# Two-layer trunk with sliding-window and stick-breaking attention and squared-ReLU MLPs

A Trainium2 kernel in Tile, and a series of changes to it. Each change is traced through the code, then its result is given.

The kernel keeps the residual stream transposed in `xT` and feeds TensorE with values split into a high and a low part, in `xg`, `attnT`, `h` and the weight tiles. `WeightStream` loads weights by DMA into three `wraw` buffers and splits them into five `wsplit` tiles, and `W.next()` hands out one unit of `UK` = 4 weight tiles. TensorE, ScalarE and VectorE issue in the order in which the code is written, and waits are added for every read that the code places after a write. Attention and scaling work is put into the queue `side` by `plan`; each `between()`, called after the products of one `kt`, first takes one entry off the queue and then runs its stages. Projections accumulate in one-bank PSUM tiles of 512 fp32 columns, with the two partial sums in columns `:S` and `S:`, or with every product in `:S` where `one` is set.

## The reference

~~~python
import math
import jax, jax.numpy as jnp
from jax import lax
import numpy as np
D_MODEL = 2048
BATCH = 1
SEQ = 256
DEPTH = 2
HEAD_DIM = 64
N_HEADS_A = D_MODEL // HEAD_DIM
N_KV_A = N_HEADS_A // 8
GROUP_A = N_HEADS_A // N_KV_A
N_HEADS_B = D_MODEL // HEAD_DIM
WINDOW = 128
BLOCK = 128
D_FF = 4 * D_MODEL
N_MIXERS = 2
N_A_LAYERS = (DEPTH + 1) // 2
N_B_LAYERS = DEPTH // 2
RMS_EPS = 1e-5
kernel_name = "hybrid_swa_sink_alibi_stickbreaking_sqrelu"
def rmsnorm(x, gain):
    xf = x.astype(jnp.float32)
    y = xf * lax.rsqrt(jnp.mean(xf * xf, axis=-1, keepdims=True) + RMS_EPS)
    return (y * gain.astype(jnp.float32)).astype(x.dtype)
def alibi_slopes(n_heads):
    return jnp.power(2.0, -8.0 * (jnp.arange(n_heads, dtype=jnp.float32) + 1.0) / n_heads)
def sliding_window_sink_attention(xn, w_qkv, w_o, sinks):
    b, s, _ = xn.shape
    nb = s // BLOCK
    qkv = xn @ w_qkv
    q_w, k_w = N_HEADS_A * HEAD_DIM, N_KV_A * HEAD_DIM
    q = qkv[..., :q_w].reshape(b, nb, BLOCK, N_KV_A, GROUP_A, HEAD_DIM)
    k = qkv[..., q_w:q_w + k_w].reshape(b, nb, BLOCK, N_KV_A, HEAD_DIM)
    v = qkv[..., q_w + k_w:].reshape(b, nb, BLOCK, N_KV_A, HEAD_DIM)
    pad = ((0, 0), (1, 0), (0, 0), (0, 0), (0, 0))
    k_win = jnp.concatenate([jnp.pad(k, pad)[:, :-1], k], axis=2)
    v_win = jnp.concatenate([jnp.pad(v, pad)[:, :-1], v], axis=2)
    scale = 1.0 / math.sqrt(HEAD_DIM)
    scores = jnp.einsum('bnqhgd,bnkhd->bnhgqk', q, k_win).astype(jnp.float32) * scale
    dist = (jnp.arange(BLOCK)[:, None] + BLOCK) - jnp.arange(2 * BLOCK)[None, :]
    key_abs = (jnp.arange(nb)[:, None] - 1) * BLOCK + jnp.arange(2 * BLOCK)[None, :]
    valid = ((dist >= 0) & (dist < WINDOW))[None, :, :] & (key_abs >= 0)[:, None, :]
    slopes = alibi_slopes(N_HEADS_A).reshape(N_KV_A, GROUP_A)
    scores = scores - slopes[None, None, :, :, None, None] * dist.astype(jnp.float32)
    scores = jnp.where(valid[None, :, None, None], scores, -jnp.inf)
    sink = sinks.astype(jnp.float32).reshape(N_KV_A, GROUP_A)[None, None, :, :, None, None]
    m = jnp.maximum(jnp.max(scores, axis=-1, keepdims=True), sink)
    p = jnp.exp(scores - m)
    p = p / (jnp.sum(p, axis=-1, keepdims=True) + jnp.exp(sink - m))
    out = jnp.einsum('bnhgqk,bnkhd->bnqhgd', p.astype(v.dtype), v_win)
    return out.reshape(b, s, N_HEADS_A * HEAD_DIM) @ w_o
def stick_breaking_attention(xn, w_qkv, w_o):
    b, s, _ = xn.shape
    nb = s // BLOCK
    qkv = xn @ w_qkv
    w = N_HEADS_B * HEAD_DIM
    q = qkv[..., :w].reshape(b, nb, BLOCK, N_HEADS_B, HEAD_DIM)
    k = qkv[..., w:2 * w].reshape(b, s, N_HEADS_B, HEAD_DIM)
    v = qkv[..., 2 * w:].reshape(b, s, N_HEADS_B, HEAD_DIM)
    q_blocks = jnp.moveaxis(q, 1, 0)
    starts = jnp.arange(nb, dtype=jnp.int32) * BLOCK
    scale = 1.0 / math.sqrt(HEAD_DIM)
    key_pos = jnp.arange(s, dtype=jnp.int32)
    def one_block(args):
        qb, start = args
        z = jnp.einsum('bqhd,bkhd->bhqk', qb, k).astype(jnp.float32) * scale
        t = start + jnp.arange(BLOCK, dtype=jnp.int32)
        before = (key_pos[None, :] < t[:, None])[None, None]
        log_beta = jax.nn.log_sigmoid(z)
        log_1m_beta = jnp.where(before, jax.nn.log_sigmoid(-z), 0.0)
        suffix = lax.cumsum(log_1m_beta, axis=3, reverse=True) - log_1m_beta
        a = jnp.where(before, jnp.exp(log_beta + suffix), 0.0)
        return jnp.einsum('bhqk,bkhd->bqhd', a.astype(v.dtype), v)
    out = lax.map(one_block, (q_blocks, starts))
    out = jnp.moveaxis(out, 0, 1).reshape(b, s, N_HEADS_B * HEAD_DIM)
    return out @ w_o
def squared_relu_mlp(xn, w_in, w_out):
    h = jax.nn.relu(xn @ w_in)
    return (h * h) @ w_out
def setup_inputs(seed: int = 0) -> dict:
    key = jax.random.key(seed)
    ks = jax.random.split(key, 12)
    d = D_MODEL
    qkv_a = (N_HEADS_A + 2 * N_KV_A) * HEAD_DIM
    qkv_b = 3 * N_HEADS_B * HEAD_DIM
    x = jax.random.normal(ks[0], (BATCH, SEQ, d), jnp.float32)
    a_w_qkv = jax.random.normal(ks[1], (N_A_LAYERS, d, qkv_a), jnp.float32) * d ** -0.5
    a_w_o = jax.random.normal(ks[2], (N_A_LAYERS, N_HEADS_A * HEAD_DIM, d), jnp.float32) * (N_HEADS_A * HEAD_DIM) ** -0.5
    a_sinks = jax.random.normal(ks[3], (N_A_LAYERS, N_HEADS_A), jnp.float32) * 0.5
    b_w_qkv = jax.random.normal(ks[4], (N_B_LAYERS, d, qkv_b), jnp.float32) * d ** -0.5
    b_w_o = jax.random.normal(ks[5], (N_B_LAYERS, N_HEADS_B * HEAD_DIM, d), jnp.float32) * (N_HEADS_B * HEAD_DIM) ** -0.5
    norm_mix = 1.0 + 0.02 * jax.random.normal(ks[6], (DEPTH, d), jnp.float32)
    norm_mlp = 1.0 + 0.02 * jax.random.normal(ks[7], (DEPTH, d), jnp.float32)
    mlp_w_in = jax.random.normal(ks[8], (DEPTH, d, D_FF), jnp.float32) * d ** -0.5
    mlp_w_out = jax.random.normal(ks[9], (DEPTH, D_FF, d), jnp.float32) * D_FF ** -0.5
    final_norm = 1.0 + 0.02 * jax.random.normal(ks[10], (d,), jnp.float32)
    return {"x": x, "a_w_qkv": a_w_qkv, "a_w_o": a_w_o, "a_sinks": a_sinks,
            "b_w_qkv": b_w_qkv, "b_w_o": b_w_o, "norm_mix": norm_mix,
            "norm_mlp": norm_mlp, "mlp_w_in": mlp_w_in, "mlp_w_out": mlp_w_out,
            "final_norm": final_norm}
def reference(x, a_w_qkv, a_w_o, a_sinks, b_w_qkv, b_w_o, norm_mix, norm_mlp,
              mlp_w_in, mlp_w_out, final_norm):
    for i in range(DEPTH):
        h = rmsnorm(x, norm_mix[i])
        j = i // N_MIXERS
        if i % N_MIXERS == 0:
            x = x + sliding_window_sink_attention(h, a_w_qkv[j], a_w_o[j], a_sinks[j])
        else:
            x = x + stick_breaking_attention(h, b_w_qkv[j], b_w_o[j])
        h = rmsnorm(x, norm_mlp[i])
        x = x + squared_relu_mlp(h, mlp_w_in[i], mlp_w_out[i])
    return rmsnorm(x, final_norm)
_drawn_inputs = setup_inputs
def setup_inputs(seed=0):
    import zlib
    import numpy as np
    out = dict(_drawn_inputs(seed))
    spreads = {}
    factors = {'norm_mix': 3.948, 'final_norm': 8.187, 'a_sinks': 5.729, 'norm_mlp': 3.301}
    for name, (base, spread) in spreads.items():
        noise = np.random.default_rng([zlib.crc32(name.encode()), seed]).standard_normal(out[name].shape)
        drawn = base * np.exp(spread * noise) if base else spread * noise
        out[name] = __import__('jax').numpy.asarray(drawn.astype(out[name].dtype))
    for name, factor in factors.items():
        out[name] = (out[name] * factor).astype(out[name].dtype)
    return out
~~~

## The kernel

This version passes the check below.

~~~python
import math
from collections import deque
from contextlib import ExitStack
import concourse.bass as bass
import concourse.tile as tile
from concourse import mybir
from concourse.masks import make_identity
from concourse._compat import with_exitstack
F32 = mybir.dt.float32
F32R = mybir.dt.float32r
AF = mybir.ActivationFunctionType
ALU = mybir.AluOpType
AX = mybir.AxisListType
ET = mybir.EngineType
P = 128
S = 256
D = 2048
HD = 64
NH = 32
NKV = 4
DFF = 8192
NDT = D // P
KC = 8
WC = 256
HALF = DFF // 2
EPS = 1e-5
BIG = 1e30
UK = 4
AHEAD = 4
PIECES = 1
RAWS = 3
class WeightStream:
    def __init__(self, nc, pool, specs):
        self.nc, self.pool, self.specs = nc, pool, specs
        self.raws, self.tiles, self.used, self.pieces, self.rest = [], [], 0, 0, None
        self.lead, self.place = 3, 0
    def transfers(self):
        if len(self.raws) < len(self.specs):
            raw = self.pool.tile([P, KC, WC], F32, name="wraw", bufs=RAWS)
            self.raws.append(raw)
            for place, src in self.specs[len(self.raws) - 1]:
                yield self.nc.sync.dma_start(out=place(raw), in_=src)
    def load(self):
        for _ in self.transfers():
            pass
    def split(self):
        nc = self.nc
        unit, piece = divmod(self.pieces, PIECES)
        if unit >= min(self.used + self.lead, len(self.specs) * KC // UK):
            return
        if piece == 0:
            self.tiles.append(self.pool.tile([P, 2, UK, WC], F32R, name="wsplit", bufs=AHEAD + 1))
        n = UK // PIECES
        c, t0 = divmod(unit * UK + piece * n, KC)
        raw, wt = self.raws[c][:, t0 : t0 + n], self.tiles[unit][:, :, piece * n : (piece + 1) * n]
        self.low()
        nc.scalar.copy(out=wt[:, 0], in_=raw)
        self.rest = raw, wt, t0 + n == KC
        self.pieces += 1
    def low(self):
        if self.rest:
            raw, wt, last = self.rest
            self.nc.vector.tensor_tensor(out=wt[:, 1], in0=raw, in1=wt[:, 0].bitcast(F32), op=ALU.subtract)
            self.rest = None
            if last:
                self.load()
    def tick(self):
        if self.place % 2 == 0:
            self.split()
        else:
            self.low()
        self.place += 1
    def next(self):
        self.used += 1
        self.place = 0
        while self.pieces < self.used * PIECES:
            self.split()
        if self.pieces == self.used * PIECES:
            self.low()
        return self.tiles[self.used - 1]
def plain(w, k0, c0):
    src = w[k0 * P : (k0 + KC) * P, c0 : c0 + WC].rearrange("(t p) c -> p t c", p=P)
    return [(lambda raw: raw, src)]
def in_parts(w, k0, c0):
    loads = []
    for t in range(0, KC, UK):
        src = w[(k0 + t) * P : (k0 + t + UK) * P, c0 : c0 + WC].rearrange("(t p) c -> p t c", p=P)
        loads.append((lambda raw, t=t: raw[:, t : t + UK], src))
    return loads
def query_pairs(w, k0, c0, c1):
    loads = []
    for u in range(2):
        for part, c in enumerate((c0, c1)):
            src = w[k0 * P : (k0 + KC) * P, c + u * HD : c + (u + 1) * HD].rearrange("(t p) c -> p t c", p=P)
            o = (2 * u + part) * HD
            loads.append((lambda raw, o=o: raw[:, :, o : o + HD], src))
    return loads
def paired_rows(w, gp, c0):
    loads = []
    for par in range(2):
        r0 = gp * 1024 + par * 512
        src = w[r0 : r0 + 512, c0 : c0 + WC].rearrange("(t d) c -> d t c", d=HD)
        loads.append((lambda raw, par=par: raw[par * HD : (par + 1) * HD], src))
    return loads
@with_exitstack
def trunk_kernel(ctx: ExitStack, tc, x, a_w_qkv, a_w_o, a_sinks, b_w_qkv, b_w_o, norm_mix, norm_mlp,
                 mlp_w_in, mlp_w_out, final_norm, out):
    nc = tc.nc
    x, out = x[0], out[0]
    wqa, woa, wqb, wob = a_w_qkv[0], a_w_o[0], b_w_qkv[0], b_w_o[0]
    halves = (0, KC)
    def columns(w):
        cs = range(0, D, WC)
        return [(k, c) for k in halves for c in cs[:2]] + [(k, c) for c in cs[2:] for k in halves]
    specs = [in_parts(wqa, 0, D), plain(wqa, KC, D)] + [plain(wqa, k, D + WC) for k in halves]
    for gp in range(2):
        for i in range(0, 8, 2):
            c0 = gp * 1024 + i * HD
            specs += [query_pairs(wqa, k, c0, c0 + 512) for k in halves]
    specs += [paired_rows(woa, k // KC, c0) for k, c0 in columns(woa)]
    def mlp_specs(l):
        r = []
        for hf in range(2):
            for c0 in range(hf * HALF, (hf + 1) * HALF, WC):
                r += [plain(mlp_w_in[l], k, c0) for k in halves]
            for c0 in range(0, D, WC):
                r += [plain(mlp_w_out[l], hf * 32 + k, c0) for k in range(0, 32, KC)]
        return r
    specs += mlp_specs(0)
    for c0 in range(0, D, WC):
        for base in (2 * D, D, 0):
            specs += [plain(wqb, k, base + c0) for k in halves]
    specs += [plain(wob, k, c0) for k, c0 in columns(wob)]
    specs += mlp_specs(1)
    const = ctx.enter_context(tc.tile_pool(name="const", bufs=1))
    stat = ctx.enter_context(tc.tile_pool(name="stat", bufs=1))
    wpool = ctx.enter_context(tc.tile_pool(name="wpool", bufs=3))
    psum = ctx.enter_context(tc.tile_pool(name="psum", bufs=1, space=bass.MemoryType.PSUM))
    ctx.enter_context(tc.manual_schedule(engines={ET.PE, ET.Activation, ET.DVE}))
    W = WeightStream(nc, wpool, specs)
    side = deque()
    def between():
        if side:
            for stage in side.popleft():
                stage()
        W.tick()
    def plan(*stages):
        for place, stage in stages:
            while len(side) <= place:
                side.append([])
            side[place].append(stage)
    def drain():
        while side:
            for stage in side.popleft():
                stage()
    def bank(tag, bufs):
        return psum.tile([P, 512], F32, name=tag, bufs=bufs)
    ident = const.tile([P, P], F32, name="ident")
    make_identity(nc, ident)
    ones = const.tile([P, P], F32, name="ones")
    nc.vector.memset(ones, 1.0)
    xT = const.tile([P, NDT, S], F32, name="xT")
    xg = const.tile([P, NDT, 2, S], F32R, name="xg")
    gains = const.tile([P, 5, NDT], F32, name="gains")
    def prep(gain, dts):
        g = [gains[:, gain, dt : dt + 1] for dt in dts]
        for n, dt in enumerate(dts):
            nc.scalar.activation(out=xg[:, dt, 0, :], in_=xT[:, dt, :], func=AF.Copy, scale=g[n])
        for n, dt in enumerate(dts):
            nc.vector.scalar_tensor_tensor(out=xg[:, dt, 1, :], in0=xT[:, dt, :], scalar=g[n],
                                           in1=xg[:, dt, 0, :].bitcast(F32), op0=ALU.mult, op1=ALU.subtract)
    def squares(dts, acc):
        sqs = [stat.tile([P, S], F32, name="sq", tag="ta", bufs=3) if dt else acc for dt in dts]
        def square():
            for sq, dt in zip(sqs, dts):
                nc.scalar.activation(out=sq, in_=xT[:, dt, :], func=AF.Square)
        def add():
            for sq, dt in zip(sqs, dts):
                if dt:
                    nc.vector.tensor_add(out=acc, in0=acc, in1=sq)
        plan((1, square), (2, add))
    def rsqrt(sums, n, name):
        v = stat.tile([P, n], F32, name=f"v{n}", tag="tb", bufs=3)
        nc.vector.tensor_scalar(out=v, in0=sums, scalar1=1.0 / D, scalar2=EPS, op0=ALU.mult, op1=ALU.add)
        s = stat.tile([P, n], F32, name=f"s{n}", tag="tb", bufs=3)
        nc.scalar.sqrt(s, v)
        nc.vector.reciprocal(out=s, in_=s)
        a = stat.tile([P, n], F32, name=f"a{n}", tag="tb", bufs=3)
        nc.vector.scalar_tensor_tensor(out=a, in0=s, scalar=-0.5, in1=s, op0=ALU.mult, op1=ALU.mult)
        nc.vector.tensor_mul(out=a, in0=a, in1=v)
        r = stat.tile([P, n], F32, name=name, bufs=2)
        nc.vector.scalar_tensor_tensor(out=r, in0=a, scalar=1.5, in1=s, op0=ALU.add, op1=ALU.mult)
        return r
    def row_scale(acc):
        b = bank("s", 4)
        nc.tensor.matmul(b[:, :S], lhsT=ones, rhs=acc, start=True, stop=True)
        return rsqrt(b[:, :S], S, "rbc")
    def col_scale(parts):
        b = bank("s", 4)
        for n, part in enumerate(parts):
            for tt in range(2):
                nc.tensor.matmul(b[:, 2 * tt : 2 * tt + 2], lhsT=part[:, tt * P : (tt + 1) * P], rhs=ones[:, :2],
                                 start=(n == tt == 0), stop=(n == len(parts) - 1 and tt == 1))
        return rsqrt(b[:, :4], 4, "rcol")
    def two_banks():
        return [bank("m", 4) for _ in range(2)]
    def chunk(banks, c, nk, act, one=False):
        for t in range(KC):
            kt = c * KC + t
            last = kt == nk - 1
            if t % UK == 0:
                wt = W.next()
            for j in range(2):
                wh, wl = [wt[:, u, t % UK, j * P : (j + 1) * P] for u in range(2)]
                b = banks[j]
                if one:
                    ops = [(b[:, :S], w, act[:, kt, u, :]) for w, u in ((wh, 0), (wh, 1), (wl, 0))]
                else:
                    ops = [(b, wh, act[:, kt, :, :]), (b[:, :S], wl, act[:, kt, 0, :])]
                    if last:
                        ops.reverse()
                for n, (o, w, a) in enumerate(ops):
                    nc.tensor.matmul(o, lhsT=w, rhs=a, start=(kt == 0 and n == 0), stop=(last and n == len(ops) - 1))
            between()
    def proj(nk, act, one=False):
        banks = two_banks()
        for c in range(nk // KC):
            chunk(banks, c, nk, act, one)
        return banks
    def proj_v(act):
        banks = two_banks()
        for kt in range(NDT):
            last = kt == NDT - 1
            if kt % UK == 0:
                wt = W.next()
            for tt in range(2):
                ah, al = [act[:, kt, u, tt * P : (tt + 1) * P] for u in range(2)]
                ops = [(banks[tt], ah, wt[:, :, kt % UK, :]), (banks[tt][:, :S], al, wt[:, 0, kt % UK, :])]
                if last:
                    ops.reverse()
                for n, (o, a, w) in enumerate(ops):
                    nc.tensor.matmul(o, lhsT=a, rhs=w, start=(kt == 0 and n == 0), stop=(last and n == 1))
            between()
        return banks
    def summed(tmp, b, name="t"):
        low = stat.tile([P, S], F32, name="low", tag="ta", bufs=3)
        nc.scalar.copy(out=low, in_=b[:, S:])
        t = stat.tile([P, S], F32, name=name, tag="tb", bufs=3)
        nc.vector.tensor_add(out=t, in0=b[:, :S], in1=low)
        return t
    def split(hi, lo, src, wait=None):
        nc.scalar.copy(out=hi, in_=src)
        def low():
            nc.vector.tensor_tensor(out=lo, in0=src, in1=hi.bitcast(F32), op=ALU.subtract)
        if wait is None:
            low()
        else:
            plan((wait, low))
    def scaled(tmp, banks, r, name, one=False):
        ts = [b[:, :S] if one else summed(tmp, b) for b in banks]
        fs = [tmp.tile([P, S], F32, name=f"{name}f", bufs=2) for _ in ts]
        for f, t in zip(fs, ts):
            nc.vector.tensor_mul(out=f, in0=t, in1=r)
        hls = [tmp.tile([P, 2, S], F32R, name=f"{name}hl", bufs=2) for _ in ts]
        def parts():
            for f, hl in zip(fs, hls):
                split(hl[:, 0, :], hl[:, 1, :], f, 0)
        plan((0, parts))
        return list(zip(fs, hls))
    def residual(b, dt, one=False):
        if one:
            nc.vector.tensor_add(out=xT[:, dt, :], in0=b[:, :S], in1=xT[:, dt, :])
            return
        t = stat.tile([P, S], F32, name="res", tag="ta", bufs=3)
        nc.vector.tensor_add(out=t, in0=b[:, :S], in1=xT[:, dt, :])
        nc.vector.tensor_add(out=xT[:, dt, :], in0=b[:, S:], in1=t)
    def ended(banks, j, gain, acc):
        dts = (2 * j, 2 * j + 1)
        for b, dt in zip(banks, dts):
            residual(b, dt)
        prep(gain, dts)
        squares(dts, acc)
    def new_acc():
        return stat.tile([P, S], F32, name="acc", bufs=2)
    def pair_scores(qf, q, kf, k):
        heads = [(slice(hh * HD, (hh + 1) * HD), bank("s", 4)) for hh in range(2)]
        for n, (u, v) in enumerate(((0, 0), (1, 0), (0, 1))):
            for rows, b in heads:
                nc.tensor.matmul(b[:, :S], lhsT=q[rows, u, P:], rhs=k[rows, v, :], start=(n == 0), stop=(n == 2))
        for rows, b in heads:
            nc.tensor.matmul(b[:, S : S + P], lhsT=qf[rows, :P], rhs=kf[rows, :P], start=True, stop=True)
        return [b for _, b in heads]
    def transposed(p, hi, lo):
        b = bank("s", 4)
        for n, src in enumerate((p[:, S : S + P], p[:, 0:P], p[:, P:S])):
            nc.tensor.transpose(b[:, n * P : (n + 1) * P], src, ident)
        split(hi, lo, b[:, : 3 * P].rearrange("p (n q) -> p n q", n=3), 0)
    def out_proj(attnT, gain):
        acc = new_acc()
        first = [two_banks(), two_banks()]
        for c in range(2):
            for j in range(2):
                chunk(first[j], c, NDT, attnT)
                if c:
                    ended(first[j], j, gain, acc)
        for j in range(2, 8):
            ended(proj(NDT, attnT), j, gain, acc)
        return acc
    def rescale(acc, col=False):
        def row():
            scale["row"] = row_scale(acc)
        def column():
            scale["col"] = col_scale([acc])
        plan((9, row))
        if col:
            plan((10, column))
    def values_in(banks, vpad):
        rc = scale["col"]
        for tt, b in enumerate(banks):
            low = stat.tile([P, S], F32, name="low", tag="ta", bufs=3)
            nc.scalar.activation(out=low, in_=b[:, S:], func=AF.Copy, scale=rc[:, 2 * tt : 2 * tt + 1])
            vf = stat.tile([P, 2, 2, HD], F32, name="vf", tag="tb", bufs=3)
            nc.vector.scalar_tensor_tensor(out=vf.rearrange("p g u d -> p (g u d)"), in0=b[:, :S],
                                           scalar=rc[:, 2 * tt : 2 * tt + 1], in1=low, op0=ALU.mult, op1=ALU.add)
            plan((0, lambda tt=tt, vf=vf: split(vpad[:, 0, tt, :, 0::2, :], vpad[:, 1, tt, :, 0::2, :], vf, 0)))
    def query_scale():
        r8 = stat.tile([P, S], F32, name="r8")
        nc.vector.tensor_scalar_mul(out=r8, in0=scale["row"], scalar1=1.0 / math.sqrt(HD))
        return r8
    scale = {}
    with tc.tile_pool(name="attn_a", bufs=1) as tmp, ExitStack() as second:
        k = tmp.tile([P, 2, 2, S], F32R, name="ka")
        kf = tmp.tile([P, 2, S], F32, name="kfa")
        vpad = tmp.tile([P, 2, 2, 2, 3, HD], F32R, name="vpad")
        nc.gpsimd.memset(vpad.bitcast(F32), 0.0)
        sums = tmp.tile([P, 4], F32, name="sums")
        nc.gpsimd.memset(sums, 1.0)
        with tc.tile_pool(name="start", bufs=1) as start:
            xin = [start.tile([P, D], F32, name=f"xin{tt}") for tt in range(2)]
            norms = [norm_mix.rearrange("l (t p) -> (l t) p", p=P), norm_mlp.rearrange("l (t p) -> (l t) p", p=P),
                     final_norm.rearrange("(t p) -> t p", p=P)]
            grows = [start.tile([2 * NDT, P], F32, name="grow0"), start.tile([3 * NDT, P], F32, name="grow1")]
            first = W.transfers()
            for c0, c1 in ((0, 512), (512, 1024), (1024, D)):
                for tt in range(2):
                    nc.sync.dma_start(out=xin[tt][:, c0:c1], in_=x[tt * P : (tt + 1) * P, c0:c1])
                if c0 == 0:
                    nc.sync.dma_start(out=grows[0], in_=norms[0])
                next(first, None)
            nc.sync.dma_start(out=grows[1][: 2 * NDT], in_=norms[1])
            nc.sync.dma_start(out=grows[1][2 * NDT :], in_=norms[2])
            for _ in range(RAWS - 1):
                W.load()
            sinks = tmp.tile([P, NH], F32, name="sinks")
            nc.scalar.dma_start(out=sinks, in_=a_sinks.to_broadcast([P, NH]))
            nsinks = tmp.tile([P, NH], F32, name="nsinks")
            nc.gpsimd.tensor_scalar(out=nsinks, in0=sinks, scalar1=-1.0, scalar2=None, op0=ALU.mult)
            dist = tmp.tile([P, 3 * P], F32, name="dist")
            nc.gpsimd.iota(dist[:, :S], pattern=[[-1, S]], base=P, channel_multiplier=1,
                           allow_small_or_imprecise_dtypes=True)
            nc.gpsimd.affine_select(out=dist[:, :S], in_=dist[:, :S], pattern=[[-1, S]], compare_op=ALU.is_ge,
                                    fill=BIG, base=P, channel_multiplier=1)
            nc.gpsimd.affine_select(out=dist[:, :S], in_=dist[:, :S], pattern=[[1, S]], compare_op=ALU.is_gt,
                                    fill=BIG, base=0, channel_multiplier=-1)
            nc.gpsimd.tensor_copy(out=dist[:, S:], in_=dist[:, P:S])
            warm = start.tile([P, 1], F32, name="warm")
            nc.scalar.activation(out=warm, in_=ones[:, :1], func=AF.Copy)
            def gains_in(n):
                b = bank("s", 4)
                rows = grows[n].shape[0]
                nc.tensor.transpose(b[:, :rows], grows[n], ident[:rows, :rows])
                nc.vector.tensor_copy(out=gains[:, 2 * n : 2 * n + rows // NDT, :].rearrange("p l t -> p (l t)"),
                                      in_=b[:, :rows])
            def turn(dt):
                b = bank("s", 4)
                for tt in range(2):
                    nc.tensor.transpose(b[:, tt * P : (tt + 1) * P], xin[tt][:, dt * P : (dt + 1) * P], ident)
                g = gains[:, 0, dt : dt + 1]
                nc.scalar.activation(out=xg[:, dt, 0, :], in_=b[:, :S], func=AF.Copy, scale=g)
                if dt % 4 != 2:
                    nc.scalar.copy(out=xT[:, dt, :], in_=b[:, :S])
                def low():
                    nc.vector.scalar_tensor_tensor(out=xg[:, dt, 1, :], in0=b[:, :S], scalar=g,
                                                   in1=xg[:, dt, 0, :].bitcast(F32), op0=ALU.mult, op1=ALU.subtract)
                    if dt % 4 == 2:
                        nc.vector.tensor_copy(out=xT[:, dt, :], in_=b[:, :S])
                if dt < 4:
                    low()
                else:
                    plan((0, low))
            def token_squares(tt):
                junk = start.tile([P, D], F32, name="junk")
                nc.scalar.activation(out=junk, in_=xin[tt], func=AF.Square, accum_out=sums[:, 2 * tt : 2 * tt + 1])
            def token_scale():
                scale["col"] = rsqrt(sums, 4, "rcol")
            def spread():
                b = bank("s", 4)
                for tt in range(2):
                    diag = stat.tile([P, P], F32, name="diag", tag="tb", bufs=3)
                    nc.vector.tensor_scalar_mul(out=diag, in0=ident, scalar1=scale["col"][:, 2 * tt : 2 * tt + 1])
                    nc.tensor.matmul(b[:, tt * P : (tt + 1) * P], lhsT=ones, rhs=diag, start=(tt == 0), stop=(tt == 1))
                scale["row"] = stat.tile([P, S], F32, name="rbc", bufs=2)
                nc.scalar.copy(out=scale["row"], in_=b[:, :S])
            def keys_in():
                for gp, b in enumerate(keys):
                    t = summed(tmp, b)
                    nc.vector.tensor_mul(out=kf[:, gp, :], in0=t, in1=scale["row"])
                    plan((0, lambda gp=gp: split(k[:, gp, 0, :], k[:, gp, 1, :], kf[:, gp, :], 0)))
            gains_in(0)
            for dt in range(4):
                turn(dt)
            plan(*[(dt - 4, lambda dt=dt: turn(dt)) for dt in range(4, NDT)], (12, lambda: token_squares(0)))
            keys = proj(NDT, xg)
            W.lead = 3
            plan((5, lambda: token_squares(1)), (4, lambda: gains_in(1)), (6, token_scale), (12, spread), (12, keys_in))
            values_in(proj_v(xg), vpad)
            r8 = query_scale()
        attnT = second.enter_context(tc.tile_pool(name="attn_a_out", bufs=1)).tile([P, NDT, 2, S], F32R, name="attnT")
        def head_pair(gp, i, qf, q):
            heads = (gp * 16 + i, gp * 16 + 8 + i)
            st = {}
            blocks = (slice(0, S), slice(S, S + P))
            def scores():
                sc = st["sc"] = tmp.tile([P, 2, 3 * P], F32, name="sc", bufs=4)
                for hh, b in enumerate(pair_scores(qf, q, kf[:, gp, :], k[:, gp])):
                    nc.vector.scalar_tensor_tensor(out=sc[:, hh, :], in0=dist,
                                                   scalar=-(2.0 ** (-8.0 * (heads[hh] + 1) / NH)),
                                                   in1=b[:, : 3 * P], op0=ALU.mult, op1=ALU.add)
                mx = tmp.tile([P, 2, 3], F32, name="mx", bufs=2)
                nc.vector.tensor_reduce(out=mx, in_=sc.rearrange("p h (b k) -> p h b k", k=P), axis=AX.X, op=ALU.max)
                nc.vector.tensor_max(out=mx[:, :, 1], in0=mx[:, :, 0], in1=mx[:, :, 1])
                nm = st["nm"] = tmp.tile([P, 2, 2], F32, name="nm", bufs=4)
                es = st["es"] = tmp.tile([P, 2, 2], F32, name="es", bufs=4)
                snk = nsinks[:, heads[0] : heads[1] + 1 : 8].unsqueeze(2).to_broadcast([P, 2, 2])
                nc.vector.scalar_tensor_tensor(out=nm, in0=mx[:, :, 1:3], scalar=-1.0, in1=snk,
                                               op0=ALU.mult, op1=ALU.min)
                nc.vector.tensor_sub(out=es, in0=nm, in1=snk)
            def powers():
                sc, nm, es = st["sc"], st["nm"], st["es"]
                den = st["den"] = tmp.tile([P, 2, 2], F32, name="den", bufs=4)
                for hh in range(2):
                    for blk, cols in enumerate(blocks):
                        nc.scalar.activation(out=sc[:, hh, cols], in_=sc[:, hh, cols], func=AF.Exp,
                                             bias=nm[:, hh, blk : blk + 1], scale=1.0,
                                             accum_out=den[:, hh, blk : blk + 1])
                nc.scalar.activation(out=es, in_=es, func=AF.Exp)
            def total():
                den = st["den"]
                nc.vector.tensor_add(out=den, in0=den, in1=st["es"])
                nc.vector.reciprocal(out=den, in_=den)
            def normalise():
                sc, den = st["sc"], st["den"]
                for hh in range(2):
                    for blk, cols in enumerate(blocks):
                        nc.scalar.activation(out=sc[:, hh, cols], in_=sc[:, hh, cols], func=AF.Copy,
                                             scale=den[:, hh, blk : blk + 1])
            def turned(pTs, u, hh):
                transposed(st["sc"][:, hh, :], pTs[hh][:, 0, :, u, :], pTs[hh][:, 1, :, u, :])
            return (scores, powers, total, normalise), turned
        def values(pTs, gp, i):
            o = bank("s", 4)
            ops = []
            for hh in range(2):
                vs = [[vpad[:, part, kt, gp, hh : hh + 2, :] for kt in range(2)] for part in range(2)]
                ps = [pTs[hh][:, part].rearrange("p n u q -> p (n u q)") for part in range(2)]
                for v, p in ((0, 0), (0, 1), (1, 0)):
                    ops += [(o, vs[v][0], ps[p][:, : 2 * S]), (o[:, S:], vs[v][1], ps[p][:, 2 * S :])]
            ops[-2:] = ops[:-3:-1]
            for n, (out, v, p) in enumerate(ops):
                nc.tensor.matmul(out, lhsT=v, rhs=p, start=(n == 0), stop=(n == len(ops) - 1))
            hi, lo = [attnT[:, gp * 8 + i : gp * 8 + i + 2, part, :].rearrange("p u (n q) -> p u n q", n=2) for part in range(2)]
            split(hi, lo, o.rearrange("p (n u q) -> p u n q", n=2, u=2), 0)
        older = None
        for n in range(8):
            gp, i = n // 4, n % 4 * 2
            qs = scaled(tmp, proj(NDT, xg, True), r8, "q", True)
            pair = [head_pair(gp, i + u, *qs[u]) for u in range(2)]
            pTs = [tmp.tile([P, 2, 3, 2, P], F32R, name="pTa", bufs=2) for _ in range(2)]
            late = [lambda u=u, hh=hh, t=pair[u][1], pTs=pTs: t(pTs, u, hh) for u in range(2) for hh in range(2)]
            late.append(lambda pTs=pTs, gp=gp, i=i: values(pTs, gp, i))
            if older:
                plan(*zip((1, 1, 7, 8, 14) if n < 7 else (0, 3, 3, 6, 12), older))
            if n < 7:
                plan(*zip((2, 6, 7, 13), pair[0][0]), *zip((5, 9, 13, 14), pair[1][0]))
            else:
                plan(*zip((2, 3, 4, 6), pair[0][0]), *zip((3, 6, 8, 11), pair[1][0]), *zip((10, 12, 13, 13, 18), late))
            older = late
        W.lead = 2
        acc = out_proj(attnT, 2)
    def mlp(layer, next_gain, acc):
        W.lead = AHEAD
        rescale(acc)
        with tc.tile_pool(name=f"mlp{layer}", bufs=1) as tmp:
            h = tmp.tile([P, 32, 2, S], F32R, name="h")
            for hf in range(2):
                for j in range(16):
                    banks = proj(NDT, xg)
                    for u in range(2):
                        t = summed(tmp, banks[u])
                        nc.vector.scalar_tensor_tensor(out=t, in0=t, scalar=0.0, in1=scale["row"], op0=ALU.max, op1=ALU.mult)
                        sq = stat.tile([P, S], F32, name="hsq", tag="tb", bufs=3)
                        nc.scalar.activation(out=sq, in_=t, func=AF.Square)
                        split(h[:, 2 * j + u, 0, :], h[:, 2 * j + u, 1, :], sq)
                if hf == 1:
                    acc = new_acc()
                for j in range(8):
                    if next_gain == 4 and hf == 1 and j == 7:
                        return acc, h
                    banks = proj(32, h)
                    if hf == 0:
                        for u in range(2):
                            residual(banks[u], 2 * j + u)
                    elif next_gain < 4:
                        ended(banks, j, next_gain, acc)
                    else:
                        for u in range(2):
                            residual(banks[u], 2 * j + u)
                        squares((2 * j, 2 * j + 1), acc)
                        for u in range(2):
                            plan((4 + 2 * u, finish(2 * j + u)))
        return acc
    def finish(dt):
        g = stat.tile([P, S], F32, name="xgain", tag="tb", bufs=3)
        nc.scalar.activation(out=g, in_=xT[:, dt, :], func=AF.Copy, scale=gains[:, 4, dt : dt + 1])
        def turned():
            b = bank("s", 4)
            for tt in range(2):
                nc.tensor.transpose(b[:, tt * P : (tt + 1) * P], g[:, tt * P : (tt + 1) * P], ident)
            nc.scalar.copy(out=xT[:, dt, :], in_=b[:, :S])
        return turned
    acc = mlp(0, 1, acc)
    W.lead = 4
    rescale(acc, col=True)
    with tc.tile_pool(name="attn_b", bufs=1) as tmp:
        later = tmp.tile([P, 2, P], F32, name="later")
        nc.gpsimd.memset(later, 0.0)
        nc.gpsimd.affine_select(out=later, in_=later, pattern=[[0, 2], [-1, P]], compare_op=ALU.is_gt,
                                fill=-BIG, base=0, channel_multiplier=1)
        attnT = tmp.tile([P, NDT, 2, S], F32R, name="attnT")
        vpads = [tmp.tile([P, 2, 2, 2, 3, HD], F32R, name=f"vpad{n}") for n in range(2)]
        rest = tmp.tile([P, S + P + 2], F32, name="rest")
        nc.gpsimd.memset(rest, 1.0)
        for n in range(2):
            nc.gpsimd.memset(vpads[n].bitcast(F32), 0.0)
        def head_pair(j, u, kt, qt):
            st = {}
            def scores():
                for hh, b in enumerate(pair_scores(qt[0], qt[1], kt[0], kt[1])):
                    nc.vector.tensor_add(out=b[:, P : 3 * P], in0=b[:, P : 3 * P], in1=later.rearrange("p u k -> p (u k)"))
                    st[hh] = b
            def gates():
                for hh in range(2):
                    b = st[hh]
                    beta = tmp.tile([P, 3 * P], F32, name="beta", bufs=4)
                    nc.scalar.activation(out=beta, in_=b[:, : 3 * P], func=AF.Sigmoid)
                    keep = tmp.tile([P, 3 * P], F32, name="keep", bufs=4)
                    nc.scalar.activation(out=keep, in_=b[:, : 3 * P], func=AF.Sigmoid, scale=-1.0)
                    st[hh] = beta, keep
            def stick(hh):
                beta, keep = st[hh]
                for c0, n, o in ((0, S, 0), (S, P, S + 1)):
                    rev = keep[:, c0 : c0 + n][:, ::-1]
                    nc.vector.tensor_tensor_scan(out=rest[:, o : o + n][:, ::-1], data0=rev, data1=rev, initial=1.0,
                                                 op0=ALU.mult, op1=ALU.bypass)
                    nc.vector.tensor_mul(out=beta[:, c0 : c0 + n], in0=beta[:, c0 : c0 + n],
                                         in1=rest[:, o + 1 : o + 1 + n])
            def turned(hh):
                beta = st[hh][0]
                st[hh] = tmp.tile([P, 2, 3 * P], F32R, name="pT", bufs=4)
                transposed(beta, *[st[hh][:, part, :].rearrange("p (n q) -> p n q", n=3) for part in range(2)])
            def values():
                o = bank("s", 4)
                ov = o.rearrange("p (u q) -> p u q", u=2)
                for hh in range(2):
                    p = st[hh]
                    v = [[vpads[j % 2][:, part, kt, u, hh : hh + 2, :] for kt in range(2)] for part in range(2)]
                    nc.tensor.matmul(o, lhsT=v[0][0], rhs=p[:, :, 0:S], start=(hh == 0), stop=False)
                    nc.tensor.matmul(ov[:, :, P:], lhsT=v[0][1], rhs=p[:, :, S:], start=False, stop=False)
                    nc.tensor.matmul(o[:, :S], lhsT=v[1][0], rhs=p[:, 0, 0:S], start=False, stop=False)
                    nc.tensor.matmul(o[:, P:S], lhsT=v[1][1], rhs=p[:, 0, S:], start=False, stop=(hh == 1))
                low = stat.tile([P, S], F32, name="low", tag="ta", bufs=3)
                nc.scalar.copy(out=low, in_=o[:, S:])
                t = stat.tile([P, S], F32, name="values", tag="tb", bufs=3)
                plan((0, lambda: nc.vector.tensor_add(out=t, in0=o[:, :S], in1=low)),
                     (1, lambda: split(attnT[:, 2 * j + u, 0, :], attnT[:, 2 * j + u, 1, :], t, 0)))
            return scores, gates, lambda: stick(0), lambda: stick(1), lambda: turned(0), lambda: turned(1), values
        for j in range(8):
            vpad = vpads[j % 2]
            values_in(proj_v(xg), vpad)
            if j == 0:
                r, r8 = scale["row"], query_scale()
            ks = scaled(tmp, proj(NDT, xg), r, "k")
            qs = scaled(tmp, proj(NDT, xg), r8, "q")
            a, b = [head_pair(j, u, ks[u], qs[u]) for u in range(2)]
            if j < 7:
                plan(*zip((3, 5, 9, 10, 12, 13, 20), a), *zip((4, 9, 12, 12, 18, 20, 24), b))
            else:
                plan(*zip((3, 5, 5, 6, 11, 12, 16), a), *zip((3, 5, 7, 9, 15, 16, 18), b))
        acc = out_proj(attnT, 3)
    acc, h = mlp(1, 4, acc)
    banks = two_banks()
    for c in range(3):
        chunk(banks, c, 32, h, True)
    drain()
    wts = [W.next() for _ in range(KC // UK)]
    parts, turns = [acc], []
    for u, b in enumerate(banks):
        dt = NDT - 2 + u
        for t in range(KC):
            wh, wl = [wts[t // UK][:, n, t % UK, u * P : (u + 1) * P] for n in range(2)]
            for n, (w, v) in enumerate(((wh, 0), (wh, 1), (wl, 0))):
                nc.tensor.matmul(b[:, :S], lhsT=w, rhs=h[:, 3 * KC + t, v, :], start=False,
                                 stop=(t == KC - 1 and n == 2))
        residual(b, dt, True)
        sq = stat.tile([P, S], F32, name="sq", tag="ta", bufs=3)
        nc.scalar.activation(out=sq, in_=xT[:, dt, :], func=AF.Square)
        parts.append(sq)
        turns.append(finish(dt))
    rc = col_scale(parts)
    for turned in turns:
        turned()
    for tiles in (slice(0, 4), slice(4, NDT)):
        for tt in range(2):
            y = xT[:, tiles, tt * P : (tt + 1) * P]
            if tt:
                nc.scalar.activation(out=y, in_=y, func=AF.Copy, scale=rc[:, 2 * tt : 2 * tt + 1])
            else:
                nc.vector.tensor_scalar_mul(out=y, in0=y, scalar1=rc[:, 2 * tt : 2 * tt + 1])
            nc.sync.dma_start(out=out[tt * P : (tt + 1) * P].rearrange("t (d p) -> t d p", p=P)[:, tiles], in_=y)
_INS = ["x", "a_w_qkv", "a_w_o", "a_sinks", "b_w_qkv", "b_w_o", "norm_mix", "norm_mlp", "mlp_w_in", "mlp_w_out",
        "final_norm"]
_OUTS = [((1, S, D), "float32")]
def kernel(**inputs):
    import numpy as _np
    import concourse.bacc as _bacc
    import concourse.tile as _tile
    from concourse import mybir as _mybir
    from concourse.bass_utils import run_bass_kernel_spmd as _run
    nc = _bacc.Bacc("TRN2", target_bir_lowering=False, num_devices=1)
    arrays, args = {}, []
    for name in _INS:
        a = _np.ascontiguousarray(inputs[name])
        arrays[f"in_{name}_dram"] = a
        args.append(nc.dram_tensor(f"in_{name}_dram", a.shape, _mybir.dt.from_np(a.dtype), kind="ExternalInput").ap())
    for i, (shape, dtype) in enumerate(_OUTS):
        dt = _mybir.dt.from_np(_np.dtype(dtype))
        args.append(nc.dram_tensor(f"out_{i}_dram", shape, dt, kind="ExternalOutput").ap())
    with _tile.TileContext(nc) as tc:
        trunk_kernel(tc, *args)
    r = _run(nc, [arrays], core_ids=[0])
    got = tuple(r.results[0][f"out_{i}_dram"] for i in range(len(_OUTS)))
    return got[0]
~~~

## The check

Each version is built for the chip and then run in the instruction-level simulator with its race detector on. The run must end, and the outputs must be finite and agree with the reference within bounds. A version can fail by a data race (a PSUM bank conflict among them), a semaphore race, a deadlock, NaN or inf, wrong values, a read of memory that it has not written, or a refusal by the build. The simulator fills memory that was never written with NaN and refuses most reads of bytes that still belong to an earlier tile. Tile gives a tile its slot at its first write; tiles of one tag take their slots in the order in which the code first writes them, while other ready work may be reordered; a deadlock over slots is found when the kernel is built.

## Change 1, to the kernel above

~~~diff
--- before.py
+++ after.py
@@ -233,13 +233,11 @@
             last = kt == NDT - 1
             if kt % UK == 0:
                 wt = W.next()
-            for tt in range(2):
-                ah, al = [act[:, kt, u, tt * P : (tt + 1) * P] for u in range(2)]
-                ops = [(banks[tt], ah, wt[:, :, kt % UK, :]), (banks[tt][:, :S], al, wt[:, 0, kt % UK, :])]
-                if last:
-                    ops.reverse()
-                for n, (o, a, w) in enumerate(ops):
-                    nc.tensor.matmul(o, lhsT=a, rhs=w, start=(kt == 0 and n == 0), stop=(last and n == 1))
+            for u, cols in ((1, S), (0, 2 * S)):
+                for tt in range(2):
+                    nc.tensor.matmul(banks[tt][:, :cols], lhsT=act[:, kt, u, tt * P : (tt + 1) * P],
+                                     rhs=wt[:, : cols // S, kt % UK, :], start=(kt == 0 and u == 1),
+                                     stop=(last and u == 0), skip_group_check=True)
             between()
         return banks
     def summed(tmp, b, name="t"):
~~~

The change reorders the products of `proj_v` so that, for each `kt`, both banks first take the narrow product with the low part of `act` and then the full-width product with the high part. Two things are to be checked: whether columns `S:` of each bank start from a fresh value when `start` is set only on the `:S` product, and whether each part of `act` still meets the right parts of `wt`.

At `kt == 0` the first product into each bank goes to `banks[tt][:, :S]` with `u == 1`, and it alone carries `start`; the product over 512 columns follows without it. Each `bank("m", 4)` tile fills one 2 KiB bank. The Trainium skill's page "PSUM — Partial Sum Buffer" states that a starting product clears the written bits of the whole bank on every quadrant it writes, and all 128 partitions are written here. Columns 256 to 511 are therefore clear when the wide product arrives, which adds in `:S` and overwrites in `S:`. The two `tt` values have separate banks, so neither start disturbs the other.

For `u == 1`, `wt[:, :1, kt % UK, :]` is the high weight part and meets the low part of `act` in `:S`. For `u == 0`, `wt[:, :2, kt % UK, :]` puts high times high in `:S` and high `act` times low weight in `S:`. These are the old code's three products, once per `kt` for 16 tiles. `stop` falls at `kt == 15` with `u == 0`, the last product of each bank, and `values_in` reads both halves only after that.

Verdict: it passes the check.

Result: the version passed the check.

## Change 2, on top of change 1

~~~diff
--- before.py
+++ after.py
@@ -205,22 +205,26 @@
     def two_banks():
         return [bank("m", 4) for _ in range(2)]
     def chunk(banks, c, nk, act, one=False):
+        begun = set()
         for t in range(KC):
             kt = c * KC + t
-            last = kt == nk - 1
             if t % UK == 0:
                 wt = W.next()
-            for j in range(2):
-                wh, wl = [wt[:, u, t % UK, j * P : (j + 1) * P] for u in range(2)]
-                b = banks[j]
-                if one:
-                    ops = [(b[:, :S], w, act[:, kt, u, :]) for w, u in ((wh, 0), (wh, 1), (wl, 0))]
-                else:
-                    ops = [(b, wh, act[:, kt, :, :]), (b[:, :S], wl, act[:, kt, 0, :])]
-                    if last:
-                        ops.reverse()
-                for n, (o, w, a) in enumerate(ops):
-                    nc.tensor.matmul(o, lhsT=w, rhs=a, start=(kt == 0 and n == 0), stop=(last and n == len(ops) - 1))
+            if one:
+                for j in range(2):
+                    wh, wl = [wt[:, u, t % UK, j * P : (j + 1) * P] for u in range(2)]
+                    for n, (w, u) in enumerate(((wh, 0), (wh, 1), (wl, 0))):
+                        nc.tensor.matmul(banks[j][:, :S], lhsT=w, rhs=act[:, kt, u, :], start=(kt == 0 and n == 0),
+                                         stop=(kt == nk - 1 and n == 2))
+            else:
+                n = t % UK
+                for m in (2 * n, 2 * n + 1):
+                    r, short = m // UK, kt - n + m % UK
+                    for u, j, cols in ((1, r, S), (0, 1 - r, 2 * S)):
+                        nc.tensor.matmul(banks[j][:, :cols], lhsT=wt[:, u, short % UK, j * P : (j + 1) * P],
+                                         rhs=act[:, short, : cols // S, :], start=(j, kt < UK) not in begun and kt < UK,
+                                         stop=(kt - n + UK == nk and m == (2 * UK - 1 if j == 0 else UK - 1) and u == 0), skip_group_check=True)
+                        begun.add((j, kt < UK))
             between()
     def proj(nk, act, one=False):
         banks = two_banks()
~~~

The change reorders the two-part products in `chunk` within each group of `UK` weight tiles, interleaving the two banks and indexing `act` by `short` instead of `kt`. Two things are to be checked: whether the `start` and `stop` flags, with `begun`, open and close each bank's accumulation correctly, and whether both parts of every `act` tile are written before `short` reaches it, including tiles filled by stages queued in `side`.

In `chunk`, `start` needs `kt < UK` and a key not yet in `begun`, so each bank starts once, at `kt == 0`, `m == 0`. Bank 0 starts on a 256-column product, which clears the whole bank's bits, so its later wide products fill `S:` correctly. Bank 1's `stop` stands at `m == 3`, before its narrow products of `m` 4 to 7. The Trainium skill's page "PSUM — Partial Sum Buffer" says that flag has no observable effect, so they still add.

Count the `between()` calls of `out_proj` from 0: `first[0]` takes 0–7, `first[1]` takes 8–15, and `first[0]` with `c == 1` begins at 16 with `kt == 8`. In the second layer, `j == 7`, pair `b` has `values` at place 18. Its `tensor_add` runs in call 19, the `split` into tile 15's high part in call 20, and the `low` it queues in call 21.

Call 21 comes after the products of `kt == 13`. There `n == 1` and `m == 3` give `short == 15`, and bank 1's wide product reads `act[:, 15, :2, :]`. The low part of `attnT[:, 15]` is unwritten, and its bytes still hold `h` of the closed pool `mlp0`; a chip would multiply that stale data too.

Verdict: it reads memory that it has not written, or goes out of bounds.

Result: the version read memory that it had not written, or went out of bounds.

~~~text
RuntimeError: Attempt to read data for sbuf tensor attnT_9133 (id: 949) accessed memory that's potentially conflicting with
  - h_3136 (line 496, id: 316)
~~~

## Change 3, to the kernel above

~~~diff
--- before.py
+++ after.py
@@ -204,28 +204,38 @@
         return rsqrt(b[:, :4], 4, "rcol")
     def two_banks():
         return [bank("m", 4) for _ in range(2)]
-    def chunk(banks, c, nk, act, one=False):
+    def chunk(banks, c, nk, act, one=False, rowwise=False):
+        begun = set()
         for t in range(KC):
             kt = c * KC + t
-            last = kt == nk - 1
             if t % UK == 0:
                 wt = W.next()
-            for j in range(2):
-                wh, wl = [wt[:, u, t % UK, j * P : (j + 1) * P] for u in range(2)]
-                b = banks[j]
-                if one:
-                    ops = [(b[:, :S], w, act[:, kt, u, :]) for w, u in ((wh, 0), (wh, 1), (wl, 0))]
-                else:
-                    ops = [(b, wh, act[:, kt, :, :]), (b[:, :S], wl, act[:, kt, 0, :])]
-                    if last:
-                        ops.reverse()
-                for n, (o, w, a) in enumerate(ops):
-                    nc.tensor.matmul(o, lhsT=w, rhs=a, start=(kt == 0 and n == 0), stop=(last and n == len(ops) - 1))
+            if one:
+                for j in range(2):
+                    wh, wl = [wt[:, u, t % UK, j * P : (j + 1) * P] for u in range(2)]
+                    for n, (w, u) in enumerate(((wh, 0), (wh, 1), (wl, 0))):
+                        nc.tensor.matmul(banks[j][:, :S], lhsT=w, rhs=act[:, kt, u, :], start=(kt == 0 and n == 0),
+                                         stop=(kt == nk - 1 and n == 2))
+            elif rowwise:
+                for u, cols in ((1, S), (0, 2 * S)):
+                    for j in range(2):
+                        nc.tensor.matmul(banks[j][:, :cols], lhsT=wt[:, u, t % UK, j * P : (j + 1) * P],
+                                         rhs=act[:, kt, : cols // S, :], start=(kt == 0 and u == 1),
+                                         stop=(kt == nk - 1 and u == 0), skip_group_check=True)
+            else:
+                n = t % UK
+                for m in (2 * n, 2 * n + 1):
+                    r, short = m // UK, kt - n + m % UK
+                    for u, j, cols in ((1, r, S), (0, 1 - r, 2 * S)):
+                        nc.tensor.matmul(banks[j][:, :cols], lhsT=wt[:, u, short % UK, j * P : (j + 1) * P],
+                                         rhs=act[:, short, : cols // S, :], start=(j, kt < UK) not in begun and kt < UK,
+                                         stop=(kt - n + UK == nk and m == 2 * UK - 1), skip_group_check=True)
+                        begun.add((j, kt < UK))
             between()
-    def proj(nk, act, one=False):
+    def proj(nk, act, one=False, rowwise=False):
         banks = two_banks()
         for c in range(nk // KC):
-            chunk(banks, c, nk, act, one)
+            chunk(banks, c, nk, act, one, rowwise)
         return banks
     def proj_v(act):
         banks = two_banks()
@@ -300,7 +310,7 @@
         first = [two_banks(), two_banks()]
         for c in range(2):
             for j in range(2):
-                chunk(first[j], c, NDT, attnT)
+                chunk(first[j], c, NDT, attnT, rowwise=True)
                 if c:
                     ended(first[j], j, gain, acc)
         for j in range(2, 8):
~~~

The change gives `chunk` a bank-interleaved product order that indexes `act` by `short`, plus a `rowwise` order that `out_proj` uses for its first two bank pairs. Two things are to be checked: whether each `xg` tile, both parts, is written by the queued `turn` stages before the `keys` projection reads it, and whether `start` and `stop` open and close every bank's accumulation correctly in both orders.

Tiles 0 to 3 of `xg` are complete before `keys`, because `turn` calls `low()` at once for `dt < 4`. For later tiles `turn(dt)` runs in `between()` call `dt - 4` and its queued `low` in call `dt - 3`. The interleaved order first reads tiles 4g and 4g+1 at `kt == 4g`, and 4g+2 and 4g+3 at `kt == 4g + 1`. The tightest is 4g+3: its `low` runs in call 4g, just before the products of `kt == 4g + 1`. Tile 15, for example, is complete in call 12 and read at `kt == 13`.

Interleaved, `begun` and `kt < UK` give each bank one start at `kt == 0`; bank 0's is narrow but clears the whole bank's written bits, so its first wide product overwrites `S:`. The last group's `m == 7` holds the final product of both banks, and both carry `stop`. In `rowwise`, each bank starts on the narrow product at `kt == 0` and stops on the wide one at `kt == 15`.

That order indexes `attnT` by `kt`. In the second layer the last low part, tile 15, is written in `out_proj`'s call 21 and first read by the products just before call 23; in the first layer `values` at place 18 leaves tiles 14 and 15 complete in call 19. Every read follows its write.

Verdict: it passes the check.

Result: the version passed the check.

## Change 4, on top of change 3

~~~diff
--- before.py
+++ after.py
@@ -310,7 +310,7 @@
         first = [two_banks(), two_banks()]
         for c in range(2):
             for j in range(2):
-                chunk(first[j], c, NDT, attnT, rowwise=True)
+                chunk(first[j], c, NDT, attnT)
                 if c:
                     ended(first[j], j, gain, acc)
         for j in range(2, 8):
~~~

The change drops `rowwise=True` from the `chunk` calls for the first two bank pairs in `out_proj`, so they too use the interleaved order that indexes `act` by `short`. Two things are to be checked: whether `begun` sets `start` once per bank while the two pairs alternate between chunks, and whether both parts of the last `attnT` tiles are written by the stages queued in `side` before `chunk` reads them.

`begun` is a fresh set in every `chunk` call, and `start` also requires `kt < UK`. The calls run `first[0]`, `first[1]` with `c == 0`, then both with `c == 1`, where `kt` is 8 to 15 and no product starts. Each of the four banks starts once, at `kt == 0`, `m == 0`, and bank separation keeps one pair's start off the other. `stop` needs `m == 7` in the last group, the final product of each bank. The flags hold.

For the second layer's last head pair, `zip((3, 5, 7, 9, 15, 16, 18), b)` puts `values` at place 18. Numbering `between()` calls of `out_proj` from 0, `values` runs in call 18, its `tensor_add` in 19, and `split` writes the high part of `attnT[:, 15]` in 20 and queues `low` for 21.

With `c == 1`, `first[0]` reaches `kt == 13` at call 21, and its products come before that call. At `m == 3`, `short` is 13 - 1 + 3 = 15, and the 512-column product into bank 1 reads both parts of tile 15. The low part has had no write; the bytes are those of `h` from the closed `mlp0` pool, so stale data is read.

Verdict: it reads memory that it has not written, or goes out of bounds.

Result: the version read memory that it had not written, or went out of bounds.

~~~text
RuntimeError: Attempt to read data for sbuf tensor attnT_9133 (id: 949) accessed memory that's potentially conflicting with
  - h_3136 (line 504, id: 316)
~~~

## Change 5, on top of change 3

~~~diff
--- before.py
+++ after.py
@@ -243,13 +243,11 @@
             last = kt == NDT - 1
             if kt % UK == 0:
                 wt = W.next()
-            for tt in range(2):
-                ah, al = [act[:, kt, u, tt * P : (tt + 1) * P] for u in range(2)]
-                ops = [(banks[tt], ah, wt[:, :, kt % UK, :]), (banks[tt][:, :S], al, wt[:, 0, kt % UK, :])]
-                if last:
-                    ops.reverse()
-                for n, (o, a, w) in enumerate(ops):
-                    nc.tensor.matmul(o, lhsT=a, rhs=w, start=(kt == 0 and n == 0), stop=(last and n == 1))
+            for u, cols in ((1, S), (0, 2 * S)):
+                for tt in range(2):
+                    nc.tensor.matmul(banks[tt][:, :cols], lhsT=act[:, kt, u, tt * P : (tt + 1) * P],
+                                     rhs=wt[:, : cols // S, kt % UK, :], start=(kt == 0 and u == 1),
+                                     stop=(last and u == 0), skip_group_check=True)
             between()
         return banks
     def summed(tmp, b, name="t"):
@@ -314,7 +312,7 @@
                 if c:
                     ended(first[j], j, gain, acc)
         for j in range(2, 8):
-            ended(proj(NDT, attnT), j, gain, acc)
+            ended(proj(NDT, attnT, rowwise=True), j, gain, acc)
         return acc
     def rescale(acc, col=False):
         def row():
~~~

The change reorders `proj_v` so that both banks take the narrow low-part product before the full-width one, and makes the remaining projections of `out_proj` use the `rowwise` order. Two things are to be checked: whether columns `S:` of each bank begin fresh when only the `:S` product at `kt == 0` carries `start`, and whether each bank receives every partial product exactly once before it is read.

In `proj_v`, `start=(kt == 0 and u == 1)` marks the `:S` product, the first into each bank. A starting product clears the written bits of its whole 2 KiB bank on the quadrants it writes, here all 512 columns of 128 partitions. The wide product of `kt == 0` then adds in `:S`, where the bits are set again, and overwrites in `S:`. The `rowwise` branch of `chunk` has the same start, and its second call has `kt` from 8, so it opens nothing again.

In `proj_v` each bank takes 16 narrow products, low `act` by high `wt`, and 16 wide ones, high `act` by both parts of `wt`. In `rowwise` it is 16 of low weight by high `act`, and 16 of high weight by both parts. No pair of the old code is repeated or missed.

`values_in` and `ended` read a bank in code that follows its last product, the one with `stop`, and wait for it. The Trainium skill's page "TensorE: Matmul & The Clock Gate" states that matmuls complete in program order, so that wait covers all 32. When `proj(NDT, attnT, rowwise=True)` begins, all 32 calls of the first two pairs have run, and `attnT` was complete by call 21.

Verdict: it passes the check.

Result: the version passed the check.
